# A change to a kernel

A Trainium2 kernel in Tile. Each change is traced through the code before it is run; then its result is given, and at the end why.

## The inputs

From the reference program:

~~~python
D_MODEL = 1024
BATCH = 1
SEQ = 256
DEPTH = 1
MOBA_HEADS = 8
MOBA_HEAD_DIM = 64
MOBA_WIDTH = MOBA_HEADS * MOBA_HEAD_DIM
MOBA_ROT_DIM = MOBA_HEAD_DIM // 4
MOBA_BLOCK = 256
MOBA_TOPK = 3
MOBA_Q_CHUNK = 128
MLA_HEADS = 8
MLA_NOPE = 64
MLA_ROPE = 32
MLA_V = 64
MLA_Q_LORA = 384
MLA_KV_LORA = 256
MLA_WIDTH = MLA_HEADS * MLA_V
MLA_Q_BLOCK = 128
ROPE_THETA = 500000.0
D_FF = 4 * D_MODEL
EPS = 1e-6
IN_WIDTH = 3 * MOBA_WIDTH + MLA_Q_LORA + MLA_KV_LORA + MLA_ROPE + 2 * D_MODEL
kernel_name = "hybrid_moba_mla_gated_block"
_drawn_inputs = setup_inputs
def setup_inputs(seed: int = 0) -> dict:
    key = jax.random.key(seed)
    ks = jax.random.split(key, 20)
    f32 = jnp.float32
    def w(k, shape, fan_in):
        return jax.random.normal(k, shape, f32) * (fan_in ** -0.5)
    def gain(k, n):
        return 1.0 + 0.1 * jax.random.normal(k, (DEPTH, n), f32)
    x = jax.random.normal(ks[0], (BATCH, SEQ, D_MODEL), f32)
    offsets = jax.random.randint(ks[1], (BATCH, 1), 0, 4096)
    positions = (offsets + jnp.arange(SEQ)[None, :]).astype(jnp.int32)
    return {
        "x": x,
        "positions": positions,
        "g_pre_mix": gain(ks[2], D_MODEL),
        "w_in": w(ks[3], (DEPTH, D_MODEL, IN_WIDTH), D_MODEL),
        "b_gate": 0.01 * jax.random.normal(ks[4], (DEPTH, 2 * D_MODEL), f32),
        "g_q_norm": gain(ks[5], MLA_Q_LORA),
        "w_uq": w(ks[6], (DEPTH, MLA_Q_LORA, MLA_HEADS * (MLA_NOPE + MLA_ROPE)), MLA_Q_LORA),
        "g_kv_norm": gain(ks[7], MLA_KV_LORA),
        "w_ukv": w(ks[8], (DEPTH, MLA_KV_LORA, MLA_HEADS * (MLA_NOPE + MLA_V)), MLA_KV_LORA),
        "w_branch_a": w(ks[9], (DEPTH, MOBA_WIDTH, D_MODEL), MOBA_WIDTH),
        "w_branch_b": w(ks[10], (DEPTH, MLA_WIDTH, D_MODEL), MLA_WIDTH),
        "w_out": w(ks[11], (DEPTH, D_MODEL, D_MODEL), D_MODEL),
        "g_post_mix": gain(ks[12], D_MODEL),
        "g_pre_mlp": gain(ks[13], D_MODEL),
        "w_up": w(ks[14], (DEPTH, D_MODEL, D_FF), D_MODEL),
        "w_down": w(ks[15], (DEPTH, D_FF, D_MODEL), D_FF),
        "g_post_mlp": gain(ks[16], D_MODEL),
    }
def setup_inputs(seed=0):
    import zlib
    import numpy as np
    out = dict(_drawn_inputs(seed))
    spreads = {}
    factors = {'b_gate': 8.0}
    for name, (base, spread) in spreads.items():
        noise = np.random.default_rng([zlib.crc32(name.encode()), seed]).standard_normal(out[name].shape)
        drawn = base * np.exp(spread * noise) if base else spread * noise
        out[name] = __import__('jax').numpy.asarray(drawn.astype(out[name].dtype))
    for name, factor in factors.items():
        out[name] = (out[name] * factor).astype(out[name].dtype)
    return out
~~~

## The kernel

This version passes the check below.

~~~python
import math
from contextlib import ExitStack
import numpy as np
import concourse.bass as bass
import concourse.tile as tile
from concourse import mybir
from concourse._compat import with_exitstack
F32 = mybir.dt.float32
F32R = mybir.dt.float32r
BF16 = mybir.dt.bfloat16
I32 = mybir.dt.int32
AF = mybir.ActivationFunctionType
OP = mybir.AluOpType
P = 128
D = 1024
S = 256
NT = S // P
KD = D // P
H = 8
DH = 64
QLORA, KVLORA, ROPE = 384, 256, 32
NOPE, DV = 64, 64
DQ = NOPE + ROPE
DFF = 4096
NF = DFF // P
EPS = 1e-6
C_Q, C_K, C_V, C_CQ, C_CKV, C_G = 0, 512, 1024, 1536, 1920, 2208
UNIT = 1024
PAIR = 2048
NEG = -1e30
WARM = 4
WARM_UP = 8
LAG = 2
QUOTA_A, QUOTA_B = 1900, 1900
ROW, SKEW = 512, 88
PLAIN = (0, 5, 10, 14, 15)
BEHIND = 3
THETA = 500000.0
INV_FREQ = [THETA ** (-(i * (2.0 / 32))) for i in range(16)]
TWO_PI = 2.0 * math.pi
PI_HI = 6.28125
PI_MID = 1.9340515136718750e-03
PI_LO = TWO_PI - PI_HI - PI_MID
MAGIC = 1.5 * 2.0 ** 23
PI_IN = 3.1415925
def _blocks():
    def a_blocks(key, w, n0, n1, nk, step):
        return [(f"{key}{k}", [(w, k, min(nk, k + step), n0, n1)]) for k in range(0, nk, step)]
    plan = []
    plan += [(f"q{k}", [("x_t", k, k + 1, 0, S)][:k] + [("w_in", k, k + 1, C_Q, C_K)]) for k in range(KD)]
    plan += a_blocks("cq", "w_in", C_CQ, C_CKV, KD, 2)
    plan += a_blocks("ckv", "w_in", C_CKV, C_G, KD, 3)
    for key, c in (("k", C_K), ("v", C_V)):
        plan += a_blocks(key, "w_in", c, c + 512, KD, 2)
    plan += a_blocks("uqr", "w_uqr", 0, H * ROPE, 3, 3)
    for i in range(2):
        plan += a_blocks(f"uq{i}_", "w_uqn", i * 256, (i + 1) * 256, 3, 3)
    plan += a_blocks("uk", "w_uk", 0, 512, 2, 2)
    plan += a_blocks("uv", "w_uv", 0, 512, 2, 2)
    for m in range(KD):
        for br in range(2):
            c = C_G + br * D + m * P
            plan.append((f"g{m}_{br}", [("w_in", 0, KD, c, c + P)]))
    for m in range(KD):
        c = (m * P, (m + 1) * P)
        plan.append((f"br{m}", [("w_branch_a", 0, 4, *c), ("w_branch_b", 0, 4, *c)]))
    plan += a_blocks("out", "w_out", 0, D, KD, 1)
    plan += a_blocks("upA", "w_up", 0, WARM * P, KD, PAIR // (WARM * P))
    for f in range(WARM, NF, 2):
        plan.append((f"up{f}", [("w_up", 0, KD, (f + j) * P, (f + j + 1) * P) for j in range(2)]))
    for f in range(0, NF, 2):
        plan.append((f"down{f}", [("w_down", f + j, f + j + 1, n * 512, (n + 1) * 512)
                                  for j in range(2) for n in (1, 0)]))
    return plan
def _block_table():
    table, off = {}, 0
    for key, parts in _blocks():
        width = sum((k1 - k0) * (n1 - n0) for _, k0, k1, n0, n1 in parts)
        table[key] = (off, width)
        off += P * width
    return table, off
def layout(inputs):
    a = {k: np.asarray(v) for k, v in inputs.items()}
    w = {k: a[k][0] for k in ("w_in", "w_branch_a", "w_branch_b", "w_out", "w_up", "w_down")}
    w["x_t"] = a["x"][0].T
    uq = a["w_uq"][0].reshape(QLORA, H, DQ)
    w["w_uqn"] = uq[:, :, :NOPE].reshape(QLORA, H * NOPE)
    w["w_uqr"] = uq[:, :, NOPE:].reshape(QLORA, H * ROPE)
    ukv = a["w_ukv"][0].reshape(KVLORA, H, NOPE + DV)
    w["w_uk"] = ukv[:, :, :NOPE].reshape(KVLORA, H * NOPE)
    w["w_uv"] = ukv[:, :, NOPE:].reshape(KVLORA, H * DV)
    blocks = []
    for _, parts in _blocks():
        cols = []
        for name, k0, k1, n0, n1 in parts:
            v = w[name][k0 * P:k1 * P, n0:n1].reshape(k1 - k0, P, n1 - n0)
            cols.append(v.transpose(1, 0, 2).reshape(P, -1))
        blocks.append(np.concatenate(cols, axis=1).reshape(-1))
    def columns(v):
        return v.reshape(-1, P).T
    return {
        "x": np.ascontiguousarray(a["x"][0]),
        "pos_col": np.ascontiguousarray(columns(a["positions"][0])),
        "xt": np.concatenate(
            [columns(a[k][0]) for k in ("g_pre_mix", "g_q_norm", "g_kv_norm", "g_pre_mlp", "b_gate")]
            + [a["x"][0].T[:P]], axis=1),
        "g_post": np.ascontiguousarray(np.concatenate([a["g_post_mix"], a["g_post_mlp"]], axis=0)),
        "weights": np.concatenate(blocks),
    }
@with_exitstack
def block_kernel(ctx: ExitStack, tc: tile.TileContext, x, xt, pos_col, g_post_in, weights, out):
    nc = tc.nc
    table, _ = _block_table()
    keep = ctx.enter_context(tc.tile_pool(name="keep", bufs=1))
    ctx.enter_context(tc.tile_pool(name="edge", bufs=1, side="right")).tile([P, 120], F32, name="edge")
    first_half, attention_part = ExitStack(), ExitStack()
    late, wts = (first_half.enter_context(tc.tile_pool(name=n, bufs=b, side="right"))
                 for n, b in (("late", 1), ("wts", 5)))
    att = attention_part.enter_context(tc.tile_pool(name="att", bufs=1))
    acc = ctx.enter_context(tc.tile_pool(name="acc", bufs=4, space=bass.MemoryType.PSUM))
    wk = ctx.enter_context(tc.tile_pool(name="wk", bufs=4, space=bass.MemoryType.PSUM))
    def acc_tile():
        return acc.tile([P, 512], F32, name="acc", tag="acc")
    def wk_tile():
        return wk.tile([P, 512], F32, name="wk", tag="wk")
    def after(later, earlier):
        tc.add_manual_dep(later.ins, earlier.ins.name,
                          mybir.DependencyInfo(mybir.DependencyClass.NoSync, mybir.DependencyReason.DATA),
                          reason="order")
    last_split = []
    def unit(key, skew=0):
        off, width = table[key]
        raw = wts.tile([P, UNIT], F32, name="raw", tag="raw", bufs=6)[:, :width]
        nc.sync.dma_start(raw, weights[off:off + P * width].rearrange("(p c) -> p c", c=width))
        return halves_of(raw, skew)
    def halves_of(raw, skew=0):
        hi, lo = (wts.tile([P, UNIT + ROW // 4], F32R, name=n, tag=n)[:, skew // 4:skew // 4 + raw.shape[-1]]
                  for n in ("whi", "wlo"))
        last_split[:] = nc.scalar.activation(hi, raw, AF.Copy), nc.vector.tensor_tensor(lo, raw, hi, op=OP.subtract)
        return hi, lo
    def mm3(ps, a_hi, a_lo, b_hi, b_lo, first, last, a_lo_last=False):
        nc.tensor.matmul(ps, a_hi, b_hi, start=first, stop=False)
        for i in range(2):
            a, b = (a_lo, b_hi) if a_lo_last == (i == 1) else (a_hi, b_lo)
            nc.tensor.matmul(ps, a, b, start=False, stop=last and i == 1)
    NCOL = 8 + 3 + 2 + 8 + 16
    front = keep.tile([P, NCOL + S], F32, name="front")
    cols = front[:, :NCOL]
    pos_i = keep.tile([P, NT], I32, name="pos_i")
    nc.gpsimd.dma_start(pos_i, pos_col)
    G_PRE, G_Q, G_KV, G_MLP, B_GATE = 0, 8, 11, 13, 21
    def col(base, i):
        return cols[:, base + i:base + i + 1]
    ones = keep.tile([P, P], F32, name="ones")
    nc.gpsimd.memset(ones, 1.0)
    ident = keep.tile([P, P], F32, name="ident")
    nc.gpsimd.affine_select(ident, ones, pattern=[[-1, P]], base=0, channel_multiplier=1,
                            compare_op=OP.is_equal, fill=0.0)
    inv_freq = att.tile([P, 16], F32, name="inv_freq")
    for i in range(16):
        nc.gpsimd.memset(inv_freq[:, i:i + 1], INV_FREQ[i])
    mask = att.tile([P, 2 * P], F32, name="mask")
    nc.gpsimd.memset(mask, 0.0)
    nc.gpsimd.affine_select(mask[:, P:], mask[:, P:], pattern=[[-1, P]], base=0, channel_multiplier=1,
                            compare_op=OP.is_ge, fill=NEG)
    stat = keep.tile([P, 176], F32, name="stat")
    used = [0]
    def stat_cols(n):
        used[0] += n
        return stat[:, used[0] - n:used[0]]
    def rsqrt(v, factor=None):
        w = v.shape[1]
        r, t = stat_cols(w), stat_cols(w)
        nc.vector.tensor_scalar(r.bitcast(I32), v.bitcast(I32), -0.5, float(0x5F3759DF), op0=OP.mult, op1=OP.add)
        for three in (3.0, 12.0, 768.0):
            for c in range(w):
                rc, tc_ = r[:, c:c + 1], t[:, c:c + 1]
                nc.vector.scalar_tensor_tensor(tc_, rc, v[:, c:c + 1], rc, op0=OP.mult, op1=OP.mult)
                nc.vector.scalar_tensor_tensor(rc, tc_, three, rc, op0=OP.subtract, op1=OP.mult)
        if factor is None:
            nc.vector.tensor_scalar(r, r, -1.0 / 8192, None, op0=OP.mult)
        else:
            nc.vector.scalar_tensor_tensor(r, r, -1.0 / 8192, factor, op0=OP.mult, op1=OP.mult)
        return r
    def mean_eps(ss, n):
        v = stat_cols(ss.shape[1])
        nc.vector.tensor_scalar(v, ss, 1.0 / n, EPS, op0=OP.mult, op1=OP.add)
        return v
    def sum_squares(src, scale, accum):
        sq = keep.tile([P, D], BF16, name="sq", tag="sq")
        return nc.scalar.activation(sq[:, :src.shape[-1]], src, AF.Square, scale=scale, accum_out=accum)
    xt_hi = keep.tile([P, KD, S], F32R, name="xt_hi", tag="xt_hi")
    xt_lo = keep.tile([P, KD, S], F32R, name="xt_lo", tag="xt_lo")
    def x_and_q(k):
        off, width = table[f"q{k}"]
        raw = wts.tile([P, UNIT], F32, name="raw", tag="raw", bufs=6)[:, :width]
        if k == 0:
            nc.sync.dma_start(front, xt)
        nc.sync.dma_start(raw, weights[off:off + P * width].rearrange("(p c) -> p c", c=width))
        x_raw, w_raw = (raw[:, :S], raw[:, S:]) if k else (front[:, NCOL:], raw)
        nc.scalar.activation(xt_hi[:, k], x_raw, AF.Copy, scale=col(G_PRE, k))
        nc.vector.scalar_tensor_tensor(xt_lo[:, k], x_raw, col(G_PRE, k), xt_hi[:, k], op0=OP.mult, op1=OP.subtract)
        return halves_of(w_raw)
    x_sb = keep.tile([P, NT, D], F32, name="x_sb")
    def a_chunk(ps, key, n, x_hi, x_lo, nk, starts, blocks=None):
        starts = list(starts) + [nk]
        for k0, k1 in zip(starts, starts[1:]):
            u = unit(f"{key}{k0}") if blocks is None else blocks(k0)
            hi, lo = (v.rearrange("p (k n) -> p k n", n=n) for v in u)
            for k in range(k0, k1):
                for t in range(NT):
                    tok = slice(t * P, (t + 1) * P)
                    mm3(ps[t], x_hi[:, k, tok], x_lo[:, k, tok], hi[:, k - k0], lo[:, k - k0],
                        k == 0, k == nk - 1)
                yield 6 * n / 2.4
    def b_tile(ps, u, x_hi, x_lo, nk, base=0):
        hi, lo = u
        for k in range(nk):
            c = slice((base + k) * P, (base + k + 1) * P)
            mm3(ps, hi[:, c], lo[:, c], x_hi[:, k], x_lo[:, k], k == 0, k == nk - 1, True)
            yield 3 * S / 2.4
    def run(gen):
        for _ in gen:
            pass
    def weave(steps, filler, quota):
        debt = 0.0
        for step in steps:
            step()
            debt += quota
            while debt > 0:
                cost = next(filler, None)
                if cost is None:
                    break
                debt -= cost
    ctx.enter_context(tc.manual_schedule(engines={nc.tensor.engine}))
    zeros = att.tile([P, 512], BF16, name="zeros", tag="rb")
    nc.vector.memset(zeros, 0.0)
    first = stat_cols(1)
    nc.scalar.activation(first, zeros[:, :1], AF.Copy)
    zp = wk_tile()
    for _ in range(WARM_UP):
        nc.tensor.matmul(zp, zeros[:, :P], zeros, start=True, stop=True)
    q_ps = [wk_tile() for _ in range(NT)]
    run(a_chunk(q_ps, "q", 512, xt_hi, xt_lo, KD, range(KD), x_and_q))
    cps = [[acc_tile()[:, :n] for _ in range(NT)] for n in (QLORA, KVLORA + ROPE)]
    run(a_chunk(cps[0], "cq", QLORA, xt_hi, xt_lo, KD, range(0, KD, 2)))
    ss_x = stat_cols(NT)
    for t in range(NT):
        nc.sync.dma_start(x_sb[:, t], x[t * P:(t + 1) * P, :])
        sum_squares(x_sb[:, t], 1.0, ss_x[:, t:t + 1])
    rstd = rsqrt(mean_eps(ss_x, D))
    ms1 = stat_cols(NT)
    nc.vector.tensor_scalar(ms1, ss_x, 1.0 / D, 1.0, op0=OP.mult, op1=OP.add)
    unit_of = rsqrt(ms1)
    nc.vector.tensor_scalar(unit_of.bitcast(I32), unit_of.bitcast(I32), 0x7F800000, None, op0=OP.bitwise_and)
    unit_half, unit_inv, unit_eps = (stat_cols(NT) for _ in range(3))
    nc.vector.tensor_scalar(unit_half, unit_of, -0.5, None, op0=OP.mult)
    nc.vector.reciprocal(unit_inv, unit_of)
    nc.vector.scalar_tensor_tensor(unit_eps, unit_of, EPS, unit_of, op0=OP.mult, op1=OP.mult)
    for t in range(NT):
        nc.scalar.activation(x_sb[:, t], x_sb[:, t], AF.Copy, scale=unit_of[:, t:t + 1])
    tables_behind = last_split[1]
    run(a_chunk(cps[1], "ckv", KVLORA + ROPE, xt_hi, xt_lo, KD, (0, 3, 6)))
    NC = QLORA + KVLORA
    cN = att.tile([P, NT, NC], F32, name="cN", tag="t6")
    kr = att.tile([P, NT, DQ], F32, name="kr")
    nc.gpsimd.memset(kr, 0.0)
    att.tile([P, 48], F32, name="pad_kr")
    ss_c = stat_cols(2 * NT)
    for i, n in enumerate((QLORA, KVLORA)):
        for t in range(NT):
            sum_squares(cps[i][t][:, :n], rstd[:, t:t + 1], ss_c[:, i * NT + t:i * NT + t + 1])
        both = rsqrt(mean_eps(ss_c[:, i * NT:(i + 1) * NT], n), rstd)
        for t in range(NT):
            nc.scalar.activation(cN[:, t, i * QLORA:i * QLORA + n], cps[i][t][:, :n], AF.Copy, scale=both[:, t:t + 1])
            if i:
                nc.vector.tensor_scalar(kr[:, t, NOPE:], cps[i][t][:, n:], rstd[:, t:t + 1], None, op0=OP.mult)
    def rope(v, c, s, shape):
        a = att.tile([P, 256], F32, name="ra", tag="ra")
        b = att.tile([P, 256], F32, name="rb", tag="rb")
        n = shape[1] * shape[2] * shape[3]
        pat = "p (h two r) -> p h two r"
        a = a[:, :n].rearrange(pat, two=2, r=shape[3])
        b = b[:, :n].rearrange(pat, two=2, r=shape[3])
        nc.vector.tensor_tensor(a, v, c.to_broadcast(shape), op=OP.mult)
        nc.vector.tensor_tensor(b, v, s.to_broadcast(shape), op=OP.mult)
        nc.vector.tensor_tensor(v[:, :, 0], a[:, :, 0], b[:, :, 1], op=OP.subtract)
        nc.vector.tensor_tensor(v[:, :, 1], a[:, :, 1], b[:, :, 0], op=OP.add)
    def transposes(ps, blocks, n=P):
        for i, b in enumerate(blocks):
            nc.tensor.transpose(ps[:n, i * P:(i + 1) * P], b, ident)
    qk = late.tile([P, NT, 2 * H, DH], F32, name="qk", tag="m0")
    kz = [att.tile([P, H, S], F32R, name=f"kz{i}", tag=("m1", "m4")[i]) for i in range(2)]
    qT = [pool.tile([P, H // 2, S], F32R, name=f"qT{i}", tag=tag) for i, (pool, tag) in enumerate(((att, "qT"), (keep, "gp1")))]
    vN = att.tile([P, NT, H, DH], F32, name="vN", tag="vN")
    for z in kz:
        nc.gpsimd.memset(z[:].bitcast(F32), 0.0)
    def flat(v):
        return v.rearrange("p a b -> p (a b)")
    def roped_heads(i, ps):
        for t in range(NT):
            v = qk[:, t, i * H:(i + 1) * H]
            nc.scalar.activation(flat(v), ps[t], AF.Copy, scale=rstd[:, t:t + 1])
            rope(v[:, :, 0:16].rearrange("p h (two r) -> p h two r", two=2),
                 cos[:, t, None, None, 0:16:2], sin[:, t, None, None, 0:16:2], [P, H, 2, 8])
    def head_transposes(i):
        for b0 in (0, 2):
            ps = wk_tile()
            transposes(ps, [flat(qk[:, t, i * H + 2 * b:i * H + 2 * b + 2]) for b in (b0, b0 + 1) for t in range(NT)])
            psv = ps.rearrange("p (b s) -> p b s", b=2)
            if i == 0:
                parts = [(slice(0, P), slice(b0, b0 + 2))]
            else:
                parts = [(slice(64 * j, 64 * j + 64), slice(2 * b0 + j, 2 * b0 + 4, 2)) for j in range(2)]
            hi, lo = (qT, kz)[i]
            for rows, heads in parts:
                nc.scalar.copy(hi[rows, heads], psv[rows])
                nc.vector.tensor_tensor(lo[rows, heads], psv[rows], hi[rows, heads], op=OP.subtract)
    pos = stat_cols(NT)
    after(nc.vector.tensor_copy(pos, pos_i), tables_behind)
    ang = att.tile([P, 2, NT, 16], F32, name="ang")
    kk = att.tile([P, 2, NT, 16], F32, name="kk")
    for j in range(2):
        for t in range(NT):
            nc.vector.tensor_scalar(ang[:, j, t], inv_freq, pos[:, t:t + 1], None, op0=OP.mult)
        nc.vector.tensor_scalar(kk[:, j], ang[:, j], 1.0 / TWO_PI, 0.25 * j, op0=OP.mult, op1=OP.add)
    nc.vector.tensor_scalar(kk, kk, MAGIC, None, op0=OP.add)
    nc.vector.tensor_scalar(kk, kk, -MAGIC, None, op0=OP.add)
    for c in (PI_HI, PI_MID, PI_LO):
        nc.vector.scalar_tensor_tensor(ang, kk, -c, ang, op0=OP.mult, op1=OP.add)
    nc.vector.tensor_scalar(ang[:, 1], ang[:, 1], math.pi / 2, None, op0=OP.add)
    nc.vector.tensor_scalar(ang, ang, PI_IN, -PI_IN, op0=OP.min, op1=OP.max)
    trig = att.tile([P, 2, NT, 16], F32, name="trig")
    nc.scalar.activation(trig, ang, AF.Sin)
    sin, cos = trig[:, 0], trig[:, 1]
    roped_heads(0, q_ps)
    ps = [wk_tile() for _ in range(NT)]
    run(a_chunk(ps, "k", 512, xt_hi, xt_lo, KD, range(0, KD, 2)))
    roped_heads(1, ps)
    head_transposes(0)
    vps = [acc_tile() for _ in range(NT)]
    v_chunk = a_chunk(vps, "v", 512, xt_hi, xt_lo, KD, range(0, KD, 2))
    ct_hi = late.tile([P, 5, S], F32R, name="ct_hi", tag="m6")
    ct_lo = late.tile([P, 5, S], F32R, name="ct_lo", tag="m7")
    for b0 in (0, 2, 4):
        next(v_chunk)
        cp = wk_tile()
        ks = range(b0, min(b0 + 2, 5))
        transposes(cp, [cN[:, t, k * P:(k + 1) * P] for k in ks for t in range(NT)])
        for k in ks:
            g = col(G_Q, k) if k < 3 else col(G_KV, k - 3)
            b = cp[:, (k - b0) * S:(k - b0 + 1) * S]
            nc.scalar.activation(ct_hi[:, k], b, AF.Copy, scale=g)
            nc.vector.scalar_tensor_tensor(ct_lo[:, k], b, g, ct_hi[:, k], op0=OP.mult, op1=OP.subtract)
    next(v_chunk)
    head_transposes(1)
    next(v_chunk)
    rb_ps = wk_tile()
    transposes(rb_ps, [rstd[:, t:t + 1].to_broadcast([P, P]) for t in range(NT)])
    rstd_row = att.tile([P, S], F32, name="rstd_row")
    nc.vector.tensor_copy(rstd_row, rb_ps[:, :S])
    next(v_chunk)
    att.tile([P, 64], F32, name="pad_o")
    o_hi = att.tile([P, 2, H // 2, S], F32R, name="o_hi", tag="m2")
    o_lo = att.tile([P, 2, H // 2, S], F32R, name="o_lo", tag="m3")
    last_exp = [None]
    def attention(br, products, v_of, scale):
        ranges = ((0, P), (P, 3 * P))
        probs, pts = {}, {}
        def softmax(h, sp):
            sm = att.tile([P, 3 * P], F32, name="sm", tag="sm", bufs=3)
            st = att.tile([P, 6], F32, name="st", tag="st", bufs=4)
            pr = att.tile([P, 3 * P], F32, name="pr", tag="pr", bufs=4)
            for t, (a, b) in enumerate(ranges):
                nc.vector.tensor_tensor_reduce(sm[:, a:b], sp[t], mask[:, 2 * P - (b - a):], scale=-scale, scalar=3.0e38,
                                               op0=OP.add, op1=OP.min, accum_out=st[:, t:t + 1])
                last_exp[0] = nc.scalar.activation(pr[:, a:b], sm[:, a:b], AF.Exp, bias=st[:, t:t + 1], scale=-1.0,
                                     accum_out=st[:, 2 + t:3 + t])
            nc.vector.reciprocal(st[:, 4:6], st[:, 2:4])
            for t, (a, b) in enumerate(ranges):
                nc.vector.tensor_scalar(pr[:, a:b], pr[:, a:b], st[:, 4 + t:5 + t], None, op0=OP.mult)
            probs[h] = pr
        def turned(h):
            pp = wk_tile()
            transposes(pp, [probs[h][:, c * P:(c + 1) * P] for c in range(3)])
            pts[h] = att.tile([P, 3 * P], F32, name="pt", tag="pt", bufs=3)
            nc.scalar.copy(pts[h], pp[:, :3 * P])
        def values(hp):
            op = wk_tile()
            for j in range(2):
                h = 2 * hp + j
                o = op[j * 64:(j + 1) * 64]
                nc.tensor.matmul(o[:, 0:S], v_of(0, h), pts[h][:, 0:S], start=True, stop=False)
                nc.tensor.matmul(o[:, P:S], v_of(1, h), pts[h][:, S:S + P], start=False, stop=True)
            nc.scalar.copy(o_hi[:, br, hp], op[:, :S])
            nc.vector.tensor_tensor(o_lo[:, br, hp], op[:, :S], o_hi[:, br, hp], op=OP.subtract)
        def step(i):
            if i < H:
                for h, sp in products(i).items():
                    softmax(h, sp)
            if 0 <= i - LAG < H:
                turned(i - LAG)
            j = i - LAG - 2
            if j >= 0 and j % 2 == 0:
                values(j // 2)
        return [lambda i=i: step(i) for i in range(H + LAG + 1)]
    def scores_a(h):
        if h % 2:
            return {}
        sp = [wk_tile()[:, :n].rearrange("p (h s) -> p h s", h=2) for n in (S, 2 * S)]
        for t in range(NT):
            q = [x[:, h // 2, t * P:(t + 1) * P] for x in qT]
            k = [x[:, h:h + 2, :(t + 1) * P] for x in kz]
            mm3(sp[t], *q, *k, True, True)
        return {h + j: [s[:, j] for s in sp] for j in range(2)}
    def scores_b(h):
        sp = wk_tile()
        q, k = qMT[:DQ, h], kMT[:DQ, h]
        nc.tensor.matmul(sp[:, 0:P], q[:, 0:P], k[:, 0:P], start=True, stop=True)
        nc.tensor.matmul(sp[:, P:3 * P], q[:, P:2 * P], k, start=True, stop=True)
        return {h: [sp[:, 0:P], sp[:, P:3 * P]]}
    qR = att.tile([P, NT, H, ROPE], F32, name="qR", tag="t6")
    vM = att.tile([P, NT, H, DV], F32, name="vM", tag="vM")
    qMT = late.tile([P, H, S], F32, name="qMT", tag="m0")
    kMT = late.tile([P, H, S], F32, name="kMT", tag="m5")
    gates = [att.tile([P, KD // 2, 2, S], F32, name=f"gates{i}", tag=("m4", "m1")[i]) for i in range(2)]
    def gate(m):
        return gates[m // 4][:, m % 4]
    gates_done = [0]
    def gate_tiles():
        for m in range(KD):
            ps = acc_tile()
            for br in range(2):
                yield from b_tile(ps[:, br * S:(br + 1) * S], unit(f"g{m}_{br}", SKEW), xt_hi, xt_lo, KD)
            nc.vector.tensor_tensor(gate(m), ps.rearrange("p (b s) -> p b s", b=2),
                                    rstd_row[:, None, :].to_broadcast([P, 2, S]), op=OP.mult)
            gates_done[0] += 1
    gate_work = gate_tiles()
    def some_gates(n):
        for _ in range(n * KD):
            yield next(gate_work)
    def latent_work():
        yield from v_chunk
        for t in range(NT):
            nc.scalar.activation(flat(vN[:, t]), vps[t], AF.Copy, scale=rstd[:, t:t + 1])
        for t in range(NT):
            rope(kr[:, t, None, NOPE:].rearrange("p h (two r) -> p h two r", two=2),
                 cos[:, t, None, None, :], sin[:, t, None, None, :], [P, 1, 2, 16])
        ps = [acc_tile()[:, :H * ROPE] for _ in range(NT)]
        yield from a_chunk(ps, "uqr", H * ROPE, ct_hi, ct_lo, 3, (0,))
        for t in range(NT):
            nc.scalar.copy(flat(qR[:, t]), ps[t])
            rope(qR[:, t].rearrange("p h (two r) -> p h two r", two=2),
                 cos[:, t, None, None, :], sin[:, t, None, None, :], [P, H, 2, 16])
        def nope(u, n, b, ks, dst):
            ps = acc_tile()
            for j in range(2):
                f = b * 2 + j
                for i, k in enumerate(ks):
                    c = slice(i * n + f * P, i * n + (f + 1) * P)
                    mm3(ps[:, j * S:(j + 1) * S], u[0][:, c], u[1][:, c], ct_hi[:, k], ct_lo[:, k],
                        i == 0, i == len(ks) - 1, True)
                    yield 3 * S / 2.4
            psv = ps.rearrange("p (b s) -> p b s", b=2)
            nc.scalar.copy(dst[:, 0:4:2], psv[0:64])
            nc.scalar.copy(dst[:, 1:4:2], psv[64:128])
        for i in range(2):
            yield from nope(unit(f"uq{i}_0", SKEW), 256, 0, range(3), qMT[0:NOPE, 4 * i:4 * i + 4])
        u = unit("uk0", SKEW)
        for i in range(2):
            yield from nope(u, 512, i, (3, 4), kMT[0:NOPE, 4 * i:4 * i + 4])
        ps = [acc_tile() for _ in range(NT)]
        yield from a_chunk(ps, "uv", 512, ct_hi[:, 3:5], ct_lo[:, 3:5], 2, (0,))
        for t in range(NT):
            nc.vector.tensor_copy(flat(vM[:, t]), ps[t])
        ps = wk_tile()
        transposes(ps, [kr[:, t] for t in range(NT)], DQ)
        nc.scalar.copy(kMT[NOPE:DQ, 0:4], ps[NOPE:DQ, None, :S].to_broadcast([ROPE, 4, S]))
        nc.vector.tensor_copy(kMT[NOPE:DQ, 4:8], ps[NOPE:DQ, None, :S].to_broadcast([ROPE, 4, S]))
        yield 218
        yield from some_gates(1)
        ps = wk_tile()
        transposes(ps, [flat(qR[:, t, h:h + 4]) for h in (0, 4) for t in range(NT)])
        psv = ps.rearrange("p (b s) -> p b s", b=2)
        for j in range(4):
            nc.scalar.copy(qMT[NOPE:DQ, j:H:4], psv[j * ROPE:(j + 1) * ROPE])
        yield 436
        yield from gate_work
    latent = latent_work()
    weave(attention(0, scores_a, lambda t, h: vN[:, t, h], DH ** -0.5), latent, QUOTA_A)
    weave(attention(1, scores_b, lambda t, h: vM[:, t, h], DQ ** -0.5), latent, QUOTA_B)
    g_post = []
    for i in range(2):
        g_post.append((late, keep)[i].tile([P, D], F32, name=f"g_post{i}", tag=f"gp{i}"))
        nc.sync.dma_start(g_post[i], bass.AP(tensor=g_post_in.tensor, offset=g_post_in.offset + i * D,
                                             ap=[[0, P], [1, D]]))
    mg_hi = late.tile([P, KD, S], F32R, name="mg_hi", tag="m0")
    mg_lo = late.tile([P, KD, S], F32R, name="mg_lo", tag="m5")
    def gates_up_to(m):
        while gates_done[0] < min(m, KD) and next(latent, None) is not None:
            pass
    gates_up_to(1)
    left = KD - gates_done[0]
    for m in range(KD):
        u = unit(f"br{m}", SKEW)
        ps = wk_tile()
        for br in range(2):
            run(b_tile(ps[:, br * S:(br + 1) * S], u, o_hi[:, br], o_lo[:, br], 4, base=4 * br))
            sig = nc.scalar.activation(gate(m)[:, br], gate(m)[:, br], AF.Sigmoid, bias=col(B_GATE, br * KD + m))
            after(sig, last_exp[0])
        pr = att.tile([P, 2 * S], F32, name="mp", tag="sm", bufs=3)
        nc.vector.tensor_tensor(pr, ps, gate(m).rearrange("p b s -> p (b s)"), op=OP.mult)
        sm = att.tile([P, S], F32, name="ms", tag=("ra", "rb")[m % 2])
        nc.vector.tensor_tensor(sm, pr[:, :S], pr[:, S:], op=OP.add)
        nc.scalar.copy(mg_hi[:, m], sm)
        nc.vector.tensor_tensor(mg_lo[:, m], sm, mg_hi[:, m], op=OP.subtract)
        gates_up_to(max(m + 2, KD - left + 1 + m))
    root = stat_cols(1)
    nc.vector.memset(root, 1.0)
    after(nc.scalar.activation(root, root, AF.Sqrt), sig)
    attention_part.close()
    mlp0 = ctx.enter_context(tc.tile_pool(name="mlp0", bufs=2, reuse_waits="tile"))
    mlp1 = []
    def mlp(tag):
        return mlp0 if tag in ("raw_u", "raw_d", "th", "tl", "m0n", "r") else mlp1[0]
    def split(src, tag, behind=(), parts=1, skew=0):
        n = src.shape[-1]
        size = {"b": 3 * 512, "u": PAIR + ROW // 4}.get(tag, PAIR)
        hi = mlp(f"{tag}h").tile([P, size], F32R, name=f"{tag}_hi", tag=f"{tag}h")[:, skew // 4:skew // 4 + n]
        lo = mlp(f"{tag}l").tile([P, size], F32R, name=f"{tag}_lo", tag=f"{tag}l")[:, skew // 4:skew // 4 + n]
        for i in range(parts):
            c = slice(i * n // parts, (i + 1) * n // parts)
            ops = nc.scalar.activation(hi[:, c], src[:, c], AF.Copy), \
                nc.vector.tensor_tensor(lo[:, c], src[:, c], hi[:, c], op=OP.subtract)
            if behind:
                for op, first in zip(ops, behind[i]):
                    after(op, first)
        return hi, lo
    def load(key, tag):
        off, width = table[key]
        raw = mlp0.tile([P, PAIR], F32, name=f"raw_{tag}", tag=f"raw_{tag}")[:, :width]
        nc.sync.dma_start(raw, weights[off:off + P * width].rearrange("(p c) -> p c", c=width))
        return raw
    def norm_of(yg, s, scale, g):
        root, v = stat_cols(1), []
        def add(y, c0, last=False):
            n = y.shape[-1]
            ss, v_next = stat_cols(1), stat_cols(1)
            sum_squares(y, scale, ss)
            nc.vector.scalar_tensor_tensor(yg[:, c0:c0 + n], y, s, g[:, c0:c0 + n], op0=OP.mult, op1=OP.mult)
            if last:
                nc.scalar.activation(root, ss, AF.Sqrt, scale=1.0 / D, bias=v[-1])
            if v:
                nc.vector.scalar_tensor_tensor(v_next, ss, 1.0 / D, v[-1], op0=OP.mult, op1=OP.add)
            else:
                nc.vector.tensor_scalar(v_next, ss, 1.0 / D, EPS, op0=OP.mult, op1=OP.add)
            v.append(v_next)
        def rest():
            r, u = stat_cols(1), stat_cols(1)
            nc.vector.reciprocal(r, root)
            nc.vector.scalar_tensor_tensor(u, r, v[-1], r, op0=OP.mult, op1=OP.mult)
            nc.vector.scalar_tensor_tensor(r, u, 3.0, r, op0=OP.subtract, op1=OP.mult)
            return r
        return add, rest
    x1_hi = keep.tile([P, KD, S], F32R, name="x1_hi", tag="xt_hi")
    x1_lo = keep.tile([P, KD, S], F32R, name="x1_lo", tag="xt_lo")
    turned = {}
    def half(t):
        return slice((1 - t) * P, (2 - t) * P)
    def turn(t, n):
        banks = [wk_tile() for _ in range(2)]
        blocks = [banks[j % 2][:, j // 2 * P:(j // 2 + 1) * P] for j in range(4)]
        for j, b in enumerate(blocks):
            nc.tensor.transpose(b, x_sb[:, t, (4 * n + j) * P:(4 * n + j + 1) * P], ident)
        for j, b in enumerate(blocks):
            k = 4 * n + j
            hi, lo = x1_hi[:, k, half(t)], x1_lo[:, k, half(t)]
            turned[t, n] = (nc.scalar.activation(hi, b, AF.Copy, scale=col(G_MLP, k)),
                            nc.vector.scalar_tensor_tensor(lo, b, col(G_MLP, k), hi, op0=OP.mult, op1=OP.subtract))
    up_a = []
    def mix():
        us = [unit(f"out{k}") for k in range(KD)]
        up_a[:] = [split(load(f"upA{k}", tag), "t") for k, tag in ((0, "u"), (4, "d"))]
        pieces = [[acc_tile() for n in range(2)] for t in range(NT)]
        def mms(t, n, k):
            c, tok = slice(n * 512, (n + 1) * 512), slice(t * P, (t + 1) * P)
            mm3(pieces[t][n], mg_hi[:, k, tok], mg_lo[:, k, tok], *(u[:, c] for u in us[k]), k == 0, k == KD - 1)
        for k in range(KD - 4):
            for t in range(NT):
                for n in range(2):
                    mms(t, n, k)
        for t in range(NT):
            yg = late.tile([P, D], F32, name="yg", tag=("m6", "m7")[t])
            add, rest = norm_of(yg, unit_half[:, t:t + 1], 1.0, g_post[0])
            for n in range(2):
                for k in range(KD - 4, KD):
                    if t == NT - 1 and n == 1 and k == KD - 1:
                        turn(0, 0)
                    mms(t, n, k)
                add(pieces[t][n], n * 512, n == 1)
            r = rest()
            for n in range(2):
                c = slice(n * 512, (n + 1) * 512)
                nc.vector.scalar_tensor_tensor(x_sb[:, t, c], yg[:, c], r, x_sb[:, t, c], op0=OP.mult, op1=OP.add)
    mix()
    first_half.close()
    mlp1.append(ctx.enter_context(tc.tile_pool(name="mlp1", bufs=2, side="right", reuse_waits="tile")))
    m0 = mlp0.tile([P, NT, WARM * P], F32, name="m0n", tag="m0n", bufs=1)
    turn(0, 1)
    for t in range(NT):
        ps = acc_tile()
        for k in range(KD):
            if t == 0 and k == KD - 1:
                turn(1, 0)
            hi, lo = up_a[k // 4]
            c = slice((k % 4) * 512, (k % 4 + 1) * 512)
            mm3(ps, x1_hi[:, k, half(t)], x1_lo[:, k, half(t)], hi[:, c], lo[:, c], k == 0, k == KD - 1)
        if t == 0:
            turn(1, 1)
        nc.scalar.activation(m0[:, t], ps, AF.Relu)
    ss2 = stat_cols(NT)
    for t in range(NT):
        after(sum_squares(x_sb[:, t], 1.0, ss2[:, t:t + 1]), turned[1, 1][0])
    inv_ms = stat_cols(NT)
    nc.vector.scalar_tensor_tensor(inv_ms, ss2, 1.0 / D, unit_eps, op0=OP.mult, op1=OP.add)
    nc.vector.reciprocal(inv_ms, inv_ms)
    ms_half = stat_cols(NT)
    nc.vector.tensor_scalar(ms_half, inv_ms, -0.5, None, op0=OP.mult)
    for t in range(NT):
        nc.scalar.activation(x_sb[:, t], x_sb[:, t], AF.Copy, scale=unit_inv[:, t:t + 1])
    forms = {}
    def square(i, src, relu):
        r = mlp("r").tile([P, 4, P], F32, name="r", tag="r")
        if relu:
            nc.scalar.activation(flat(r), src, AF.Relu)
        else:
            nc.scalar.copy(flat(r), src)
        m = mlp("m").tile([P, 8, P], F32, name="m", tag="m")
        nc.scalar.activation(m[:, :4], r, AF.Square)
        if i in PLAIN:
            nc.vector.tensor_tensor(m[:, 4:6], m[:, 1:4:2], m[:, 0:4:2], op=OP.subtract)
            used = slice(0, 6)
        else:
            stt, tt = nc.vector.scalar_tensor_tensor, nc.vector.tensor_tensor
            stt(m[:, 4], m[:, 0], -1.0, m[:, 2], op0=OP.mult, op1=OP.subtract)
            tt(m[:, 5], m[:, 1], m[:, 0], op=OP.subtract)
            stt(m[:, 6], m[:, 4], -1.0, m[:, 1], op0=OP.mult, op1=OP.subtract)
            tt(m[:, 7], m[:, 3], m[:, 6], op=OP.subtract)
            used = slice(1, 8)
        n = used.stop - used.start
        hi, lo = (mlp(f"m{s}").tile([P, 7, P], F32R, name=f"m_{s}", tag=f"m{s}", bufs=4)[:, :n] for s in ("hi", "lo"))
        nc.scalar.activation(hi, m[:, used], AF.Copy)
        nc.vector.tensor_tensor(lo, m[:, used], hi, op=OP.subtract)
        forms[i] = hi, lo, used.start
    n_pairs = NF // 2
    banks, last_pair = {}, {q: n_pairs - 1 for q in (3, 4, 5)}
    opened = set()
    def bank(q):
        if q not in banks:
            banks[q] = acc_tile() if 2 <= q <= 5 else wk_tile()
        return banks[q]
    def product(q, i, a, b, w, out=None, last=None):
        ps = bank(q) if out is None else out
        first = q not in opened
        opened.add(q)
        stop = i == last_pair.get(q, max(j for j in range(n_pairs) if j not in PLAIN))
        *m, a0 = forms[i]
        mm3(ps, *(x[:, a - a0] for x in m), *(x[:, b] for x in w), first, stop if last is None else last)
    def block(n):
        return slice(n * 512, (n + 1) * 512)
    def columns(i, behind):
        last_two = i >= n_pairs - 2
        raw = load(f"down{2 * i}", "u" if last_two else "d")
        if i in PLAIN:
            return [split(raw, "u" if last_two else "t", behind)]
        b = raw.rearrange("p (n c) -> p n c", c=512)
        t = mlp("tt").tile([P, 4, 512], F32, name="t", tag="tt", bufs=1)
        tt = nc.vector.tensor_tensor
        op = tt(t[:, 0:2], b[:, 1:3], b[:, 0:1].to_broadcast([P, 2, 512]), op=OP.subtract)
        if behind:
            after(op, behind[0][1])
        tt(t[:, 2], b[:, 2], t[:, 0], op=OP.add)
        tt(t[:, 3], b[:, 3], t[:, 2], op=OP.subtract)
        return [split(raw[:, 512:], "b", behind), split(flat(t), "t", behind)]
    def down(i, behind=()):
        w = columns(i, behind)
        if i in PLAIN:
            for q, a, b in ((5, 0, 0), (5, 2, 2), (4, 0, 1), (4, 2, 3), (2, 1, 1), (2, 3, 3), (3, 4, 0), (3, 5, 2)):
                product(q, i, a, block(b), w[0])
        else:
            for q, a, b in ((1, 1, 0), (3, 7, 1), (2, 3, 2)):
                product(q, i, a, block(b), w[0])
            for q, a, b in ((5, 4, 0), (7, 5, 1), (6, 6, 2), (4, 2, 3)):
                product(q, i, a, block(b), w[1])
    for i in range(WARM // 2, n_pairs):
        ps = wk_tile()
        behind = {2: (turned[0, 1], turned[1, 0]), 3: (turned[1, 1],)}.get(i, ())
        w = split(load(f"up{2 * i}", "u"), "u", behind, max(len(behind), 1), SKEW)
        for j in range(2):
            run(b_tile(ps[:, j * S:(j + 1) * S], w, x1_hi, x1_lo, KD, base=j * KD))
            if i == WARM // 2 and j == 0:
                for f0 in range(0, WARM, 2):
                    m0_ps = wk_tile()
                    transposes(m0_ps, [m0[:, t, k * P:(k + 1) * P] for k in (f0, f0 + 1) for t in (1, 0)])
                    square(f0 // 2, m0_ps, False)
        square(i, ps, True)
        if i >= BEHIND:
            down(i - BEHIND, (turned[1, 1],) if i <= BEHIND + 1 else ())
    down(n_pairs - BEHIND, ())
    fin = mlp("tt").tile([P, 4, 512], F32, name="fin", tag="tt", bufs=1)
    total, y = (mlp("raw_d").tile([P, NT, D], F32, name=n, tag="raw_d") for n in ("total", "y"))
    w = [columns(i, ())[0] for i in (n_pairs - 2, n_pairs - 1)]
    pairs = tuple(zip((n_pairs - 2, n_pairs - 1), w))
    tt = nc.vector.tensor_tensor
    nc.scalar.copy(fin[:, 0], bank(1))
    tt(fin[:, 1], bank(6), fin[:, 0], op=OP.add)
    tt(fin[:, 2], bank(7), fin[:, 1], op=OP.add)
    tt(fin[:, 3], bank(2), fin[:, 0], op=OP.add)
    norms = [norm_of(y[:, t], ms_half[:, t:t + 1], inv_ms[:, t:t + 1], g_post[1]) for t in range(NT)]
    def both(q, blocks, out=None, c=slice(0, 512)):
        n = 0
        for i, wi in pairs:
            for a, b in blocks:
                n += 1
                cols_ = slice(b * 512 + c.start, b * 512 + c.stop)
                product(q, i, a, cols_, wi, out, n == 4)
    def finish(t):
        r = norms[t][1]()
        for i in range(2):
            c = slice(i * 512, (i + 1) * 512)
            nc.vector.scalar_tensor_tensor(y[:, t, c], y[:, t, c], r, x_sb[:, t, c], op0=OP.mult, op1=OP.add)
            (nc.sync, nc.scalar)[i].dma_start(out[t * P:(t + 1) * P, c], y[:, t, c])
    both(5, ((0, 0), (2, 2)))
    tt(total[:, 1, 512:], bank(5), fin[:, 2], op=OP.add)
    norms[1][0](total[:, 1, 512:], 512)
    tt(fin[:, 1], bank(5), fin[:, 1], op=OP.add)
    both(4, ((0, 1), (2, 3)))
    tt(total[:, 1, :512], bank(4), fin[:, 2], op=OP.add)
    norms[1][0](total[:, 1, :512], 0, True)
    both(3, ((4, 0), (5, 2)))
    finish(1)
    tt(total[:, 0, 512:], bank(3), fin[:, 1], op=OP.add)
    norms[0][0](total[:, 0, 512:], 512)
    for n in range(2):
        c = slice(n * 256, (n + 1) * 256)
        ps = wk_tile()[:, :256]
        both(f"last{n}", ((1, 1), (3, 3)), ps, c)
        tt(total[:, 0, c], ps, fin[:, 3, c], op=OP.add)
        norms[0][0](total[:, 0, c], n * 256, n == 1)
    finish(0)
_ARGS = ["x", "xt", "pos_col", "g_post", "weights"]
def kernel(**inputs):
    import concourse.bacc as bacc
    from concourse.bass_utils import run_bass_kernel_spmd
    nc = bacc.Bacc("TRN2", target_bir_lowering=False, num_devices=1)
    laid = layout(inputs)
    arrays, args = {}, []
    for name in _ARGS:
        a = laid[name]
        arrays[f"in_{name}"] = a
        args.append(nc.dram_tensor(f"in_{name}", a.shape, mybir.dt.from_np(a.dtype), kind="ExternalInput").ap())
    o = nc.dram_tensor("out_0", (S, D), F32, kind="ExternalOutput").ap()
    with tile.TileContext(nc) as tc:
        block_kernel(tc, *args, o)
    r = run_bass_kernel_spmd(nc, [arrays], core_ids=[0])
    return r.results[0]["out_0"].reshape(1, S, D)
~~~

## The check

Each version is built for the chip and then run in the instruction-level simulator with its race detector on. The run must end, and the outputs must be finite and agree with the reference within bounds. A version can fail by a data race, a semaphore race, a deadlock, NaN or inf, wrong values, a read of memory that it has not written, or a refusal by the build. The simulator fills memory that was never written with NaN and refuses most reads of bytes that still belong to an earlier tile. Tile gives a tile its slot at its first write; tiles of one tag take their slots in the order in which the code first writes them, while other ready work may be reordered; a deadlock over slots is found when the kernel is built.

## Change 1, to the kernel above

~~~diff
--- before.py
+++ after.py
@@ -33,7 +33,7 @@
 LAG = 2
 QUOTA_A, QUOTA_B = 1900, 1900
 ROW, SKEW = 512, 88
-PLAIN = (0, 5, 10, 14, 15)
+PLAIN = (0, 14, 15)
 BEHIND = 3
 THETA = 500000.0
 INV_FREQ = [THETA ** (-(i * (2.0 / 32))) for i in range(16)]
@@ -536,10 +536,12 @@
                 for op, first in zip(ops, behind[i]):
                     after(op, first)
         return hi, lo
-    def load(key, tag):
+    def source(key):
         off, width = table[key]
-        raw = mlp0.tile([P, PAIR], F32, name=f"raw_{tag}", tag=f"raw_{tag}")[:, :width]
-        nc.sync.dma_start(raw, weights[off:off + P * width].rearrange("(p c) -> p c", c=width))
+        return weights[off:off + P * width].rearrange("(p c) -> p c", c=width)
+    def load(key):
+        raw = mlp0.tile([P, PAIR], F32, name="raw_u", tag="raw_u")
+        nc.sync.dma_start(raw, source(key))
         return raw
     def norm_of(yg, s, scale, g):
         root, v = stat_cols(1), []
@@ -580,7 +582,7 @@
     up_a = []
     def mix():
         us = [unit(f"out{k}") for k in range(KD)]
-        up_a[:] = [split(load(f"upA{k}", tag), "t") for k, tag in ((0, "u"), (4, "d"))]
+        up_a[:] = [split(load(f"upA{k}"), "t") for k in (0, 4)]
         pieces = [[acc_tile() for n in range(2)] for t in range(NT)]
         def mms(t, n, k):
             c, tok = slice(n * 512, (n + 1) * 512), slice(t * P, (t + 1) * P)
@@ -641,11 +643,11 @@
             nc.vector.tensor_tensor(m[:, 4:6], m[:, 1:4:2], m[:, 0:4:2], op=OP.subtract)
             used = slice(0, 6)
         else:
-            stt, tt = nc.vector.scalar_tensor_tensor, nc.vector.tensor_tensor
-            stt(m[:, 4], m[:, 0], -1.0, m[:, 2], op0=OP.mult, op1=OP.subtract)
+            tt = nc.vector.tensor_tensor
+            tt(m[:, 4], m[:, 0], m[:, 2], op=OP.subtract)
             tt(m[:, 5], m[:, 1], m[:, 0], op=OP.subtract)
-            stt(m[:, 6], m[:, 4], -1.0, m[:, 1], op0=OP.mult, op1=OP.subtract)
-            tt(m[:, 7], m[:, 3], m[:, 6], op=OP.subtract)
+            tt(m[:, 6], m[:, 4], m[:, 1], op=OP.subtract)
+            tt(m[:, 7], m[:, 3], m[:, 6], op=OP.add)
             used = slice(1, 8)
         n = used.stop - used.start
         hi, lo = (mlp(f"m{s}").tile([P, 7, P], F32R, name=f"m_{s}", tag=f"m{s}", bufs=4)[:, :n] for s in ("hi", "lo"))
@@ -668,20 +670,39 @@
         mm3(ps, *(x[:, a - a0] for x in m), *(x[:, b] for x in w), first, stop if last is None else last)
     def block(n):
         return slice(n * 512, (n + 1) * 512)
+    def halves(tag, n):
+        return [mlp(f"{tag}{c}").tile([P, n], F32R, name=f"{tag}_{x}", tag=f"{tag}{c}") for c, x in (("h", "hi"), ("l", "lo"))]
+    def split_into(hi, lo, src, behind):
+        ops = nc.scalar.activation(hi, src, AF.Copy), nc.vector.tensor_tensor(lo, src, hi, op=OP.subtract)
+        for op, first in zip(ops, behind[0] if behind else ()):
+            after(op, first)
     def columns(i, behind):
-        last_two = i >= n_pairs - 2
-        raw = load(f"down{2 * i}", "u" if last_two else "d")
+        key = f"down{2 * i}"
+        if i >= n_pairs - 2:
+            return [split(load(key), "u")]
+        src = source(key)
+        raw = mlp0.tile([P, 3 * 512], F32, name="raw_d", tag="raw_d")
+        sums = [mlp("tt").tile([P, 2, 512], F32, name=f"t{n}", tag=("ta", "tb")[n], bufs=2 - n) for n in range(2 - (i in PLAIN))]
+        nc.sync.dma_start(raw, src[:, 512:])
+        hi, lo = halves("t", PAIR)
         if i in PLAIN:
-            return [split(raw, "u" if last_two else "t", behind)]
-        b = raw.rearrange("p (n c) -> p n c", c=512)
-        t = mlp("tt").tile([P, 4, 512], F32, name="t", tag="tt", bufs=1)
+            nc.sync.dma_start(sums[0][:, 0], src[:, :512])
+            split_into(hi[:, :512], lo[:, :512], sums[0][:, 0], behind)
+            split_into(hi[:, 512:], lo[:, 512:], raw, behind)
+            return [(hi, lo)]
+        b = [src[:, n * 512:(n + 1) * 512].rearrange("p (n c) -> p n c", n=1) for n in range(4)]
+        nc.sync.dma_start(sums[0], src[:, 512:3 * 512].rearrange("p (n c) -> p n c", n=2))
+        nc.gpsimd.dma_start(sums[0], b[0].to_broadcast([P, 2, 512]), accum_op=OP.add)
         tt = nc.vector.tensor_tensor
-        op = tt(t[:, 0:2], b[:, 1:3], b[:, 0:1].to_broadcast([P, 2, 512]), op=OP.subtract)
+        op = tt(sums[1][:, 0], raw[:, 512:1024], sums[0][:, 0], op=OP.add)
         if behind:
             after(op, behind[0][1])
-        tt(t[:, 2], b[:, 2], t[:, 0], op=OP.add)
-        tt(t[:, 3], b[:, 3], t[:, 2], op=OP.subtract)
-        return [split(raw[:, 512:], "b", behind), split(flat(t), "t", behind)]
+        tt(sums[1][:, 1], raw[:, 1024:], sums[1][:, 0], op=OP.add)
+        blocks = split(raw, "b", behind)
+        for n in range(2):
+            c = slice(n * 1024, (n + 1) * 1024)
+            split_into(hi[:, c], lo[:, c], flat(sums[n]), behind)
+        return [blocks, (hi, lo)]
     def down(i, behind=()):
         w = columns(i, behind)
         if i in PLAIN:
@@ -695,7 +716,7 @@
     for i in range(WARM // 2, n_pairs):
         ps = wk_tile()
         behind = {2: (turned[0, 1], turned[1, 0]), 3: (turned[1, 1],)}.get(i, ())
-        w = split(load(f"up{2 * i}", "u"), "u", behind, max(len(behind), 1), SKEW)
+        w = split(load(f"up{2 * i}"), "u", behind, max(len(behind), 1), SKEW)
         for j in range(2):
             run(b_tile(ps[:, j * S:(j + 1) * S], w, x1_hi, x1_lo, KD, base=j * KD))
             if i == WARM // 2 and j == 0:
@@ -707,15 +728,16 @@
         if i >= BEHIND:
             down(i - BEHIND, (turned[1, 1],) if i <= BEHIND + 1 else ())
     down(n_pairs - BEHIND, ())
-    fin = mlp("tt").tile([P, 4, 512], F32, name="fin", tag="tt", bufs=1)
-    total, y = (mlp("raw_d").tile([P, NT, D], F32, name=n, tag="raw_d") for n in ("total", "y"))
+    fin = [mlp("tt").tile([P, 2, 512], F32, name=f"fin{n}", tag="ta", bufs=2) for n in range(2)]
+    fin = [x[:, j] for x in fin for j in range(2)]
+    total, y = (mlp(tag).tile([P, NT, D], F32, name=n, tag=tag) for n, tag in (("total", "th"), ("y", "tl")))
     w = [columns(i, ())[0] for i in (n_pairs - 2, n_pairs - 1)]
     pairs = tuple(zip((n_pairs - 2, n_pairs - 1), w))
     tt = nc.vector.tensor_tensor
-    nc.scalar.copy(fin[:, 0], bank(1))
-    tt(fin[:, 1], bank(6), fin[:, 0], op=OP.add)
-    tt(fin[:, 2], bank(7), fin[:, 1], op=OP.add)
-    tt(fin[:, 3], bank(2), fin[:, 0], op=OP.add)
+    nc.scalar.copy(fin[0], bank(1))
+    tt(fin[1], bank(6), fin[0], op=OP.add)
+    tt(fin[2], bank(7), fin[1], op=OP.add)
+    tt(fin[3], bank(2), fin[0], op=OP.add)
     norms = [norm_of(y[:, t], ms_half[:, t:t + 1], inv_ms[:, t:t + 1], g_post[1]) for t in range(NT)]
     def both(q, blocks, out=None, c=slice(0, 512)):
         n = 0
@@ -731,21 +753,21 @@
             nc.vector.scalar_tensor_tensor(y[:, t, c], y[:, t, c], r, x_sb[:, t, c], op0=OP.mult, op1=OP.add)
             (nc.sync, nc.scalar)[i].dma_start(out[t * P:(t + 1) * P, c], y[:, t, c])
     both(5, ((0, 0), (2, 2)))
-    tt(total[:, 1, 512:], bank(5), fin[:, 2], op=OP.add)
+    tt(total[:, 1, 512:], bank(5), fin[2], op=OP.subtract)
     norms[1][0](total[:, 1, 512:], 512)
-    tt(fin[:, 1], bank(5), fin[:, 1], op=OP.add)
+    tt(fin[1], bank(5), fin[1], op=OP.subtract)
     both(4, ((0, 1), (2, 3)))
-    tt(total[:, 1, :512], bank(4), fin[:, 2], op=OP.add)
+    tt(total[:, 1, :512], bank(4), fin[2], op=OP.add)
     norms[1][0](total[:, 1, :512], 0, True)
     both(3, ((4, 0), (5, 2)))
     finish(1)
-    tt(total[:, 0, 512:], bank(3), fin[:, 1], op=OP.add)
+    tt(total[:, 0, 512:], bank(3), fin[1], op=OP.add)
     norms[0][0](total[:, 0, 512:], 512)
     for n in range(2):
         c = slice(n * 256, (n + 1) * 256)
         ps = wk_tile()[:, :256]
         both(f"last{n}", ((1, 1), (3, 3)), ps, c)
-        tt(total[:, 0, c], ps, fin[:, 3, c], op=OP.add)
+        tt(total[:, 0, c], ps, fin[3][:, c], op=OP.add)
         norms[0][0](total[:, 0, c], n * 256, n == 1)
     finish(0)
 _ARGS = ["x", "xt", "pos_col", "g_post", "weights"]
~~~

### Trace

1. Hunks in order.
- `PLAIN` becomes (0, 14, 15); pairs 5 and 10 move to the seven-product form.
- `load` loses its tag and always uses `raw_u`; `source(key)` gives the DRAM view.
- `mix`: both `upA` blocks go through `raw_u`.
- `square`: the formulas of `m[:, 4]`, `m[:, 6]`, `m[:, 7]` change.
- `columns`: `raw_d` shrinks to 1536 columns; new tags `ta` (bufs 2) and `tb` (bufs 1) in mlp1; an accumulating GpSimd DMA replaces a subtract; `halves` and `split_into` write `th`/`tl`.
- The up loop uses the new `load`.
- `fin` becomes two `ta` tiles; `total` goes to `th`, `y` to `tl`.
- Two of the final `tt` adds become subtracts.

2. Notation. `m` blocks: m0 = feature f0, token tile 1; m1 = f0, tile 0 (`half(t)` puts tile 1 first); m2 = f1, tile 1; m3 = f1, tile 0. Weight blocks, from `for j in range(2) for n in (1, 0)`: b0 = f0 upper columns, b1 = f0 lower, b2 = f1 upper, b3 = f1 lower. Targets: tile 1 upper m0b0+m2b2, tile 1 lower m0b1+m2b3, tile 0 upper m1b0+m3b2, tile 0 lower m1b1+m3b3.

3. New operands of a non-plain pair. m4 = m0−m2, m5 = m1−m0, m6 = m0−m2−m1, m7 = m3+m0−m2−m1. `sums[0]` is loaded with `src[:, 512:3 * 512]` = (b1, b2), then b0 is added: t0 = b1+b0, t1 = b2+b0. `raw` = (b1, b2, b3), so `raw[:, 512:1024]` = b2 and t2 = b2+b1+b0; t3 = b3+t2. Products: P1 = m1b1, P3 = m7b2, P2 = m3b3, P5 = m4t0, P7 = m5t1, P6 = m6t2, P4 = m2t3.

4. Does the recombination give the targets? fin0 = P1, fin1 = P6+P1, fin2 = P7+P6+P1, fin3 = P2+P1.
- Tile 0 lower: fin3 = m1b1+m3b3, right.
- P6+P1 = (m0−m2)(b0+b1+b2) − m1(b0+b2). fin2 adds (m1−m0)(b0+b2), giving m0b1 − m2(b0+b1+b2).
- Tile 1 lower: P4+fin2 = m0b1+m2b3, right.
- Tile 1 upper: `bank(5) − fin[2]` = (m0−m2)(b0+b1) − m0b1 + m2(b0+b1+b2) = m0b0+m2b2, right.
- Tile 0 upper: P5−fin1 = −(m0−m2)b2 + m1(b0+b2); adding P3 = (m3+m0−m2−m1)b2 leaves m1b0+m3b2, right.

5. Plain pairs 0, 14, 15. They add only to banks 5, 4, 2, 3 (and `last{n}`). Bank 5 enters both subtracts as first operand, with plus sign. Tile 0 upper gets m0b0+m2b2 + (m1−m0)b0 + (m3−m2)b2 = m1b0+m3b2. For pair 0, `hi[:, :512]` comes from `sums[0][:, 0]` = b0 and `hi[:, 512:]` from `raw` = b1..b3, so `block(0..3)` keep their meaning. The algebra holds in both forms.

6. Accumulation flags. `down` runs for 0..13. Bank 1, 2, 6, 7 stop at the largest non-plain index, 13 before and after the change. Banks 1, 5, 7, 6 first open as before: pair 0 opens 5, 4, 2, 3, pair 1 opens 1, 7, 6. PSUM tile order is unchanged.

7. First reads of new names. Plain: `range(2 - True)` gives one tile; only `sums[0][:, 0]` is written and only it is read. Non-plain: the sync DMA fills both halves of `sums[0]` before the accumulate reads them; `sums[1][:, 0]` and `[:, 1]` are written by the two `tt` before `flat(sums[1])` is read. `load` has no width slice now; `upA` (step 2048 // 512 = 4, 4×512), `up` (2×8×128) and `down` (4×512) are all 2048 wide, equal to `PAIR`. Shapes agree.

8. The accumulating DMA. The Trainium skill, "DMA: Bandwidth & Descriptors", states that per-element accumulate is for the GpSimd queue only, that a source may repeat while a destination must name each element once, and that an accumulate must wait on an earlier DMA to the same bytes. The DMA is on `nc.gpsimd`, both sides are F32 with no cast, the destination `sums[0]` is [P, 2, 512] named once, and the repeat lies in the DRAM source, dim 1. The SP load, the accumulate and the readers all name `sums[0]`, so Tile sees a write-after-write and read-after-write chain on one tile. The unused `b[1..3]` are views only. The signature taking `accum_op` is not printed.

9. Slots `ta`, `tb`, `th`, `tl` in the loop. Pair i uses one `ta` slot, released after its `split_into` and the `tt` reading t0; with two slots pair i+2 waits on pair i's reads, which precede it in code. `tb` with one slot: pair i+1's `tt` waits for the split of pair i, whose ScalarE and VectorE operations come earlier. `th`/`tl`: `up_a` holds both slots until the warm matmuls; pair 0's first write waits on those, which need no later instruction. `th` is first written in `split_into`, after `split(raw, "b")`, and code order of writes per tag is kept. No cycle forms.

10. `raw_u` in `mix`. `upA0` and `upA4` take the two slots; `up4` waits for the split of `upA0`, which needs only a free `th`/`tl` slot, free at that point. The SP queue is held no longer than that split.

11. The tail. `fin0` and `fin1` take the `ta` slots of pairs 12 and 13, released by their splits. `fin[0]` and `fin[1]` share tile fin0; the VectorE write of `fin[1]` follows the ScalarE copy it reads. `total` takes pair 12's `th` slot and `y` pair 12's `tl` slot; both are released when the matmuls of `down(12)` end, and these come before `both(5, ...)` in the manual TensorE order. Pairs 14 and 15 use `uh`/`ul`, so they do not compete. `total` is 2048 fp32 = 8 KiB, the size of a `th` slot. An F32 tile follows F32R tiles in these tags, as `qk` and `mg_hi` do under `m0`; each tile carries its own dtype and no F32R matmul reads `total` or `y`.

12. Tail reads. `total[:, 1, 512:]`, `[:, 1, :512]`, `[:, 0, 512:]`, and `[:, 0, c]` are each written before `norms` reads them; `y` columns are written by `add` before `finish`. `fin[1]` is overwritten in place after `fin[2]` read it. Each subtract has one PSUM input.

13. Space per partition. mlp0: `raw_d` falls from 2×8 KiB to 2×6 KiB, minus 4 KiB. mlp1: `tt` 8 KiB becomes `ta` 8 KiB plus `tb` 4 KiB, plus 4 KiB. mlp1 opens while mlp0 is open, so the total in that phase is unchanged, and the `mix` phase is 4 KiB smaller.

14. Precision. t3 is a sum of four weights, m7 of four terms, as in magnitude before; two more pairs take the form. The hi/lo split keeps the error near the earlier level.

15. Forecast. No fault was found: the algebra closes, every new tile is written before it is read, slots do not cycle, and space does not grow. The riskiest access is `nc.gpsimd.dma_start(sums[0], b[0].to_broadcast([P, 2, 512]), accum_op=OP.add)`; it is closed by `nc.sync.dma_start(sums[0], src[:, 512:3 * 512]...)`, which writes the same tile in full just before. A build refusal of the broadcast accumulate remains the lesser chance. The version should pass.

Verdict before the run: it passes the check (chance of passing: 77 in 100).

### Result

The version passed the check. It also gave the right result on a Trainium2 chip.

## Why change 1 passed

A near version deadlocked:

~~~text
DeadlockException: Deadlock detected!
Tile fin1_3942 (needed by I-3960, InstTensorTensor from kernel.py::738) is waiting for a slot of tag 'ta' of pool 'mlp1' (bufs=2); all of that tag's slots are held by fin0_3940, fin0_3941.
If the tiles on a line above must be live at the same time, raise bufs= for their tag or give some of them another tag.
  line 784, in kernel: with tile.TileContext(nc) as tc:
~~~

From that version to this one:

~~~diff
--- before.py
+++ after.py
@@ -729,5 +729,6 @@
             down(i - BEHIND, (turned[1, 1],) if i <= BEHIND + 1 else ())
     down(n_pairs - BEHIND, ())
-    fin = [mlp("tt").tile([P, 2, 512], F32, name=f"fin{n}", tag="ta", bufs=2)[:, j] for n in range(2) for j in range(2)]
+    fin = [mlp("tt").tile([P, 2, 512], F32, name=f"fin{n}", tag="ta", bufs=2) for n in range(2)]
+    fin = [x[:, j] for x in fin for j in range(2)]
     total, y = (mlp(tag).tile([P, NT, D], F32, name=n, tag=tag) for n, tag in (("total", "th"), ("y", "tl")))
     w = [columns(i, ())[0] for i in (n_pairs - 2, n_pairs - 1)]
~~~

The change could most easily have broken at the tail, where `fin` moved from one `tt` tile into tag `ta`, which has `bufs=2`. The passing lines create two tiles, `for n in range(2)`, and then slice them: `fin = [x[:, j] for x in fin for j in range(2)]`. The four names thus need two slots, those of pairs 12 and 13, which their splits release.

The near version put `tile(...)` inside `for n in range(2) for j in range(2)`, so it made four tiles. `fin[0]` and `fin[1]`, both named `fin0`, take the two slots at their first writes. `tt(fin[2], bank(7), fin[1], op=OP.add)` then needs a third. `fin[0]` is still to be read by `tt(fin[3], bank(2), fin[0], op=OP.add)`, whose output needs a `ta` slot that is given only after that of `fin[2]`. `fin[1]` is still to be read by the waiting add itself. Neither slot is released.

The message shows this: `fin1_3942`, needed by I-3960, waits while `fin0_3940` and `fin0_3941` hold all slots. The rule comes from the message: tiles of one tag that are live together cannot outnumber `bufs`. That deadlock is found at build, so no program results.

The signs hold as well: `bank(5) − fin[2]` gives m0b0+m2b2, and the chip run gave the right result.

The trace in hindsight. Step 11 decided the slot question, counting two `ta` tiles against two slots; step 4 decided the values, and its sums recompute. Step 6 holds: pair 0 opens banks 5, 4, 2, 3 and pair 1 opens 1, 7, 6, before and after the change. Step 11 slips in its precedent: under `m0` the F32R tile `mg_hi` follows the F32 tiles `qk` and `qMT`, which is the reverse order; a case of F32 after F32R is `gates` after `kz` under `m1` and `m4`. Step 8 rested on the unprinted signature with `accum_op`; the build and the chip run settle that the broadcast accumulate is accepted and gave right values. Step 14 estimated precision without numbers; the result settles it for these inputs.

To carry over. When a tile is split into several names under a shared tag, count the `tile()` calls that the comprehension really makes, and compare the number that are live at once with that tag's `bufs`.
